# A change to a kernel

A Trainium2 kernel in raw Bass. Each change is traced through the code before it is run; then its result is given, and at the end why.

## The inputs

From the reference program:

~~~python
D_MODEL = 2048
BATCH = 1
SEQ = 256
DEPTH = 1
MEM_LEN = 256
HEAD_DIM = 128
DIFF_HEADS = 8
DIFF_HALF = HEAD_DIM // 2
DIFF_WIDTH = DIFF_HEADS * HEAD_DIM
MOBA_HEADS = 8
MOBA_WIDTH = MOBA_HEADS * HEAD_DIM
D_MIX = DIFF_WIDTH + MOBA_WIDTH
IN_COLS = 3 * DIFF_WIDTH + 3 * MOBA_WIDTH + D_MIX
MOBA_BLOCK = 256
MOBA_TOPK = 3
MOBA_Q_CHUNK = 32
DENSE_Q_BLOCK = 128
MEM_HEADS = 4
MEM_WIDTH = MEM_HEADS * HEAD_DIM
EPS = 1e-6
SPLITS = [DIFF_WIDTH, 2 * DIFF_WIDTH, 3 * DIFF_WIDTH,
          3 * DIFF_WIDTH + MOBA_WIDTH, 3 * DIFF_WIDTH + 2 * MOBA_WIDTH,
          3 * DIFF_WIDTH + 3 * MOBA_WIDTH]
kernel_name = "hybrid_diffattn_moba_gated_memxattn"
_drawn_inputs = setup_inputs
def setup_inputs(seed: int = 0) -> dict:
    key = jax.random.key(seed)
    ks = jax.random.split(key, 16)
    f32 = jnp.float32
    def w(k, shape, fan_in):
        return jax.random.normal(k, shape, f32) * fan_in ** -0.5
    def gain(k, shape):
        return 1.0 + 0.02 * jax.random.normal(k, shape, f32)
    return {
        "x": jax.random.normal(ks[0], (BATCH, SEQ, D_MODEL), f32),
        "mem": jax.random.normal(ks[1], (BATCH, MEM_LEN, D_MODEL), f32),
        "norm_mix_g": gain(ks[2], (DEPTH, D_MODEL)),
        "w_in": w(ks[3], (DEPTH, D_MODEL, IN_COLS), D_MODEL),
        "lambda_q1": 0.1 * jax.random.normal(ks[4], (DEPTH, DIFF_HALF), f32),
        "lambda_k1": 0.1 * jax.random.normal(ks[5], (DEPTH, DIFF_HALF), f32),
        "lambda_q2": 0.1 * jax.random.normal(ks[6], (DEPTH, DIFF_HALF), f32),
        "lambda_k2": 0.1 * jax.random.normal(ks[7], (DEPTH, DIFF_HALF), f32),
        "subln_g": gain(ks[8], (DEPTH, HEAD_DIM)),
        "w_out": w(ks[9], (DEPTH, D_MIX, D_MODEL), D_MIX),
        "norm_mem_g": gain(ks[10], (DEPTH, D_MODEL)),
        "mem_norm_g": gain(ks[11], (DEPTH, D_MODEL)),
        "w_q_mem": w(ks[12], (DEPTH, D_MODEL, MEM_WIDTH), D_MODEL),
        "w_kv_mem": w(ks[13], (DEPTH, D_MODEL, 2 * MEM_WIDTH), D_MODEL),
        "w_o_mem": w(ks[14], (DEPTH, MEM_WIDTH, D_MODEL), MEM_WIDTH),
        "final_g": gain(ks[15], (D_MODEL,)),
    }
def setup_inputs(seed=0):
    import zlib
    import numpy as np
    out = dict(_drawn_inputs(seed))
    spreads = {}
    factors = {'norm_mix_g': 4.109,
     'lambda_k1': 5.593,
     'lambda_q2': 5.852,
     'subln_g': 8.0,
     'norm_mem_g': 8.0,
     'mem_norm_g': 8.0,
     'final_g': 2.744}
    for name, (base, spread) in spreads.items():
        noise = np.random.default_rng([zlib.crc32(name.encode()), seed]).standard_normal(out[name].shape)
        drawn = base * np.exp(spread * noise) if base else spread * noise
        out[name] = __import__('jax').numpy.asarray(drawn.astype(out[name].dtype))
    for name, factor in factors.items():
        out[name] = (out[name] * factor).astype(out[name].dtype)
    return out
~~~

## The kernel

This version passes the check below. Parts that the changes do not touch are left out, as marked.

~~~python
from contextlib import ExitStack
import concourse.bass as bass
from concourse import mybir
F32 = mybir.dt.float32
F32R = mybir.dt.float32r
I32 = mybir.dt.int32
U16 = mybir.dt.uint16
ACT = mybir.ActivationFunctionType
ALU = mybir.AluOpType
AX = mybir.AxisListType
P = 128
SEQ = 256
DM = 2048
NT = SEQ // P
KO = DM // P
COLS = 512
GK = 4
NG = KO // GK
HEADS = 8
PAIRS = 2 * HEADS // 2
# ... lines 21 to 23 left out
SPLITS = 4
RAW = 8
EPS = 1e-6
# ... lines 27 to 30 left out
RSQRT_SEED = float(0x5F3759DF)
# ... lines 32 to 34 left out
        self.name, self.maps, self.scale, self.first_pair = name, maps, scale, first_pair
# ... lines 36 to 38 left out
TAIL = ([("out", 0, g) for g in range(3)] + [("out", 1, g) for g in range(3)]
        + [("out", 0, 3), ("out", 1, 3)] + [("out", 2, g) for g in range(4)] + [("km", 0, g) for g in range(3)]
        + [("out", 3, g) for g in range(4)] + [("km", 0, 3)] + [("qm", 0, g) for g in range(4)]
        + [("vm", 0, g) for g in range(4)])
WO_HALF0 = 2 * len(TAIL)
TAIL_GROUP0 = PAIRS * 2 * NG
TAIL_HALF0 = 2 * TAIL_GROUP0
STREAM = [(what, n, g, hf) for what, n, g in TAIL for hf in range(2)] + [
    ("wo", n, 0, hf) for n in range(4) for hf in range(2)]
BLOCKS = (("x", 0, 4), ("x", 1, 6), ("x", 2, 4), ("x", 3, 6))
TURNS = (("mem", 0), ("mem", 1), ("mem", 2), ("mem", 3), ("x1", 0), ("x1", 1), ("x1", 2), ("x1", 3))
TURN_SPLIT = ((12, 13), (14, 15), (16, 17), (20, 21), (23, 24), (27, 28), (33, 34), (39, 39))
# ... lines 51 to 60 stand in the diff
P_TURN_AT = (10, 11)
MEM_LOAD_AT = 14
class Slots:
    def __init__(self, values, y, yT_made, yT):
# ... lines 65 to 68 left out
def done_at(what, n, g):
    return TAIL_HALF0 + 2 * (TAIL.index((what, n, g)) + 1)
def wait(engine, semaphore, value):
    if isinstance(value, int) and value <= 0:
        return
    engine.wait_ge(semaphore, value)
def program(nc, x, mem, norm_mix_g, w_in, lambda_q1, lambda_k1, lambda_q2, lambda_k2,
            subln_g, w_out, norm_mem_g, mem_norm_g, w_q_mem, w_kv_mem, w_o_mem, final_g, out):
    with ExitStack() as ctx:
        def sbuf(name, shape, dtype=F32):
            return ctx.enter_context(nc.sbuf_tensor(name, shape, dtype))
        def sem(name):
            return ctx.enter_context(nc.semaphore(name))
        w_raw = sbuf("w_raw", [P, RAW, GK // 2, COLS])
        w_hi = sbuf("w_hi", [P, SPLITS, GK // 2, COLS], F32R)
        w_lo = sbuf("w_lo", [P, SPLITS, GK // 2, COLS], F32R)
# ... lines 85 to 89 left out
        cT_lo = sbuf("cT_lo", [P, GK, SEQ], F32R)
        xs = sbuf("xs", [P, NT, DM])
# ... lines 92 to 109 left out
        final_gs = w_raw[:, 0:2].rearrange("p h k n -> p (h k n)")
# ... lines 111 to 121 left out
        qkT_sb, at = carve(pool, 0, 4, SEQ)
        gate_sb, at = carve(pool, at, NT, 2 * P)
        sig_sb, at = carve(pool, at, NT, 2 * P)
        prob_sb, at = carve(pool, at, 2, 2, SEQ + P)
        y_sb, at = carve(pool, at, NT, 2 * P)
        junk, at = carve(pool, at, COLS)
# ... lines 128 to 132 left out
        qm_sb, at = carve(pool, 0, NT, COLS)
        km_sb, at = carve(pool, at, NT, COLS)
        vm_sb = qm_sb
        qmT_sb, at = carve(pool, at, 4, SEQ)
        kmT_sb, at = carve(pool, at, 4, SEQ)
# ... lines 138 to 141 left out
        pm_sb, at = carve(mem_flat, 0, NT, 4, SEQ)
        pmT_sb, at = carve(mem_flat, at, NT, 4, 2, P)
        pm_planes, _ = carve(pool, 0, NT, 2, COLS)
        pm_planesT, _ = carve(pool, 4 * COLS, NT, 2, COLS)
        result = mems
        prob_planes, at = carve(mem_flat, 0, 2, SEQ + P)
        prob_planes = prob_planes.bitcast(U16)
        probT_planes, at = carve(mem_flat, at, 2, SEQ + P)
        probT_planes = probT_planes.bitcast(U16)
        qk_planes, at = carve(mem_flat, at, NT, COLS)
        qk_planes = qk_planes.bitcast(U16)
        qkT_planes, at = carve(mem_flat, at, NT, COLS)
        qkT_planes = qkT_planes.bitcast(U16)
        y_planes, at = carve(mem_flat, at, NT, 2 * P)
# ... lines 156 to 165 left out
        def columns(start, *shape):
            return carve(small, start, *shape)
        x_sq, at = columns(0, NT)
        x_ms, at = columns(at, NT)
        r_x, at = columns(at, NT)
        neg_r_x, at = columns(at, NT)
# ... lines 172 to 174 left out
        newton, at = columns(at, 4)
        neg_max, at = columns(at, 2, 2, 2)
        exp_sum, at = columns(at, 2, 2, 2)
        inv_sum1, at = columns(at, 2, 2)
        mix, at = columns(at, 2, 2)
        inv_sum0, at = columns(at, 2, 2)
        inv_sq, at = columns(at, 2, 2)
        o_sq, at = columns(at, 2, 2)
        o_ms, at = columns(at, 2, 2)
        r_o, at = columns(at, 2, 2)
        y_scale, at = columns(at, 2, 2)
        lam_dot, at = columns(at, 2)
        lam_exp, at = columns(at, 2)
        neg_lam, at = columns(at, 1)
        mem_sq4, at = columns(at, NT, 4)
        mem_sq, at = columns(at, NT)
        sub_gain, at = columns(at, 1)
        warm, at = columns(at, 1)
        x1_tot, at = columns(at, NT)
        x2_tot, at = columns(at, NT)
        mem_ms, at = columns(at, NT)
        r_mem, at = columns(at, NT)
        x1_sq, at = columns(at, NT, 4)
        x1_ms, at = columns(at, NT)
        r_x1, at = columns(at, NT)
        q_scale, at = columns(at, NT)
        neg_max_m, at = columns(at, NT, 4)
        sum_m, at = columns(at, NT, 4)
        inv_sum_m, at = columns(at, NT, 4)
        x2_sq, at = columns(at, NT, 5)
# ... lines 205 to 210 stand in the diff
        x_loaded = [sem(f"x_loaded{n}") for n in range(len(X_PARTS))]
        mem_loaded = sem("mem_loaded")
        mix_gain_loaded = sem("mix_gain_loaded")
        gains_loaded = sem("gains_loaded")
        warm_ready = sem("warm_ready")
# ... lines 216 to 221 left out
        lo_made = sem("lo_made")
        half_done = sem("half_done")
# ... lines 224 to 282 left out
        r_x1_steps = sem("r_x1_steps")
        q_scale_ready = sem("q_scale_ready")
        qm_ready = sem("qm_ready")
        qmT_made = sem("qmT_made")
# ... lines 287 to 293 stand in the diff
        inv_m_ready = sem("inv_m_ready")
        pm_ready = sem("pm_ready")
        pm_planes_ready = sem("pm_planes_ready")
        pm_turned = [[sem(f"pm_turned{t}{g}") for g in range(2)] for t in range(NT)]
        pmT_ready = sem("pmT_ready")
        omT_made = sem("omT_made")
        omT_hi_ready = sem("omT_hi_ready")
        omT_ready = sem("omT_ready")
        wo_done = sem("wo_done")
# ... lines 303 to 308 stand in the diff
        out_stored = sem("out_stored")
        rows = "(h k p) n -> h p k n"
        in_slabs = w_in[0].rearrange("(h k p) (s c) -> h p k s c", k=GK // 2, p=P, c=HEADS * P)
        tail_groups = {"out": w_out[0].rearrange(rows, k=GK // 2, p=P),
                       "qm": w_q_mem[0].rearrange(rows, k=GK // 2, p=P),
                       "km": w_kv_mem[0].rearrange(rows, k=GK // 2, p=P),
                       "vm": w_kv_mem[0].rearrange(rows, k=GK // 2, p=P),
                       "wo": w_o_mem[0].rearrange(rows, k=GK // 2, p=P)}
# ... lines 317 to 326 left out
        def merged_rows(b):
            source, n = TURNS[b]
            return mems[:, :, n * COLS:(n + 1) * COLS] if source == "mem" else block_planes[b % 2]
        def turn_operands(b, k):
            source, n = TURNS[b]
            rows_k = merged_rows(b)[:, :, k * P:(k + 1) * P]
            if source == "x1":
                his, los, at_k = qm_rows(n, k // 2)
                hi, lo = his[:, at_k + k % 2], los[:, at_k + k % 2]
            else:
                hi, lo = aT_hi[:, GK * n + k], aT_lo[:, GK * n + k]
# ... lines 338 to 343 stand in the diff
            SLABS = {("diff", 0): (0, 1), ("diff", 1): (2, 6), ("moba", 0): (3, 4), ("moba", 1): (5, 7)}
            def load_pair_half(kind, pair, local, n):
                wait(sp, lo_made, PAIR_HALVES * pair + n - RAW + 1)
                for part, slab in enumerate(SLABS[kind.name, n // (2 * NG)]):
                    sp.dma_start(w_raw[:, n % RAW, :, part * 2 * P:(part + 1) * 2 * P],
                                 in_slabs[n % (2 * NG)][:, :, slab, bass.ds(2 * P * local, 2 * P)]
                                 ).then_inc(half_loaded[n % RAW], 16)
            def load_x(n):
                a, b = X_PARTS[n]
                sp.dma_start(xs[:, :, a:b], x_tiles[:, :, a:b]).then_inc(x_loaded[n], 16)
            def turn_probabilities(a, u):
                sp.wait_ge(planes_ready, 2 * a + u + 1)
# ... lines 356 to 358 left out
            def turn_qk(a, t):
                sp.wait_ge(qk_planes_ready, 2 * a + t + 1)
# ... lines 361 to 363 left out
            def turn_y(a):
                sp.wait_ge(y_planes_ready, a + 1)
# ... lines 366 to 377 left out
            for n in range(PAIR_HALVES):
# ... lines 379 to 381 left out
                if n == 5:
# ... lines 383 to 385 left out
                    sp.dma_start(gains[2 * KO:2 * KO + 1, :], subln_g).then_inc(gains_loaded, 16)
                if n == 6:
                    for i, vec in enumerate((lambda_q1, lambda_k1, lambda_q2, lambda_k2)):
                        sp.dma_start(lam_in[:, i], vec[0].partition_broadcast(P)).then_inc(lam_loaded, 16)
# ... lines 390 to 400 left out
            for i, (what, n, g, hf) in enumerate(STREAM):
                first_col = n * COLS + (COLS if what == "vm" else 0)
                sp.wait_ge(lo_made, TAIL_HALF0 + i - RAW + 1)
# ... lines 404 to 408 left out
                for b in range(len(TURNS)):
                    for t in range(NT):
                        if i == TURN_SPLIT[b][t] + 9:
                            sp.wait_ge(turn_planes, NT * b + t + 1)
# ... lines 413 to 416 left out
                for t in range(NT):
                    if i == KM_TURN[t] + 9:
                        sp.wait_ge(km_planes_ready, t + 1)
                        sp.dma_start_transpose(km_planesT[:, t].bitcast(U16).rearrange("p (i q) -> p i q", q=P),
                                               km_planes[:, t].bitcast(U16)).then_inc(km_turned[t], 16)
                if i == PM_TURN_AT:
                    for t in range(NT):
                        for g in range(2):
                            sp.wait_ge(pm_planes_ready, 2 * t + g + 1)
                            sp.dma_start_transpose(pm_planesT[:, t, g].bitcast(U16)
                                                   .rearrange("p (i q) -> p i q", q=P),
                                                   pm_planes[:, t, g].bitcast(U16)).then_inc(pm_turned[t][g], 16)
                if i == MEM_LOAD_AT:
                    sp.wait_ge(probT_ready, 2 * PAIRS)
                    sp.dma_start(mems[:, :, :], mem_tiles).then_inc(mem_loaded, 16)
            sp.wait_ge(lo_made, TAIL_HALF0 + WO_HALF0 + 2)
# ... lines 433 to 443 stand in the diff
            pool_e.memset(ident[:, :], 0.0).then_inc(ident_ready, 1)
            pool_e.memset(warm, 0.0).then_inc(warm_ready, 1)
            pool_e.iota(dist[:, :], pattern=[[1, SEQ]], base=-P, channel_multiplier=-1,
# ... lines 447 to 453 left out
            for h in range(HEADS):
                for kind in range(2):
                    pool_e.memset(slopes[:, kind * HEADS + h:kind * HEADS + h + 1],
# ... lines 457 to 462 stand in the diff
                    pe.wait_ge(first_lo, 1)
                else:
                    wait(pe, lo_made, half + 1)
                for k in range(GK // 2):
                    if first_half and k == 1:
                        pe.wait_ge(lo_made, 1)
                    for t in range(NT):
                        tok = slice(t * P, (t + 1) * P)
                        acc = ps[:, banks[t], :]
                        pe.matmul(acc, hi[:, k0 + k, tok], w_hi[:, slot, k], start=first and k == 0, stop=False)
# ... lines 473 to 475 left out
                m.then_inc(half_done, 1)
# ... lines 477 to 521 left out
            def attend_values(n, a, slots):
                if n == slots.values:
                    pe.wait_ge(v_ready, 2 * a + 2)
                    for u in range(2):
                        pe.wait_ge(probT_ready, 2 * a + u + 1)
                        head = slice(u * P, (u + 1) * P)
# ... lines 528 to 596 left out
            for w, (what, n, g) in enumerate(TAIL):
                if (what, n, g) == ("out", 0, 0):
                    pe.wait_ge(qk_planes_ready, 2 * PAIRS)
                    pe.wait_ge(yT_ready, PAIRS - 1)
                if (what, n, g) == ("out", 1, 0):
                    pe.wait_ge(v_ready, 2 * PAIRS)
# ... lines 603 to 608 left out
                if what == "vm" and g == 0:
                    pe.wait_ge(x1_ready, NT * 4)
                if what == "qm":
                    pe.wait_ge(turn_lo, 2 * (TURNS.index(("x1", g)) + 1))
                for hf in range(2):
                    if (what, n, g, hf) == ("out", 0, 3, 1):
                        pe.wait_ge(yT_ready, PAIRS)
                    if what == "qm":
                        hi, lo, k0 = qm_rows(g, hf)
# ... lines 618 to 623 stand in the diff
                        attend_values(2 * w + hf, PAIRS - 1, LAST)
                    if (what, n, g, hf) == ("vm", 0, 0, 0):
                        transpose_queries()
# ... lines 627 to 639 stand in the diff
                tok = slice(t * P, (t + 1) * P)
                acc = ps[:, bank, 0:width]
                before = [b for _, _, b in WO_PIECES[0]]
                if t == 1 and bank in before:
                    pe.wait_ge(x2_ready, before.index(bank) + 1)
                if piece == 0:
                    pe.wait_ge(omT_hi_ready, t + 1)
                def split_rows(h):
                    half = 2 * (col // COLS) + h // 2
                    cols = slice(col % COLS, col % COLS + width)
                    if half < SPLITS:
                        return wo_hi[:, half, h % 2, cols], wo_lo[:, half, h % 2, cols]
                    return w_hi[:, half % SPLITS, h % 2, cols], w_lo[:, half % SPLITS, h % 2, cols]
                for h in range(4):
                    if t == 0 and h % 2 == 0:
                        pe.wait_ge(lo_made, TAIL_HALF0 + WO_HALF0 + 2 * piece + h // 2 + 1)
                    hi, lo = split_rows(h)
                    pe.matmul(acc, cT_hi[:, h, tok], hi, start=h == 0, stop=False)
                    pe.matmul(acc, cT_hi[:, h, tok], lo, start=False, stop=False)
                if piece == 0:
                    pe.wait_ge(omT_ready, t + 1)
# ... lines 661 to 667 stand in the diff
                project_output(0, piece)
            for piece in range(len(WO_PIECES[1])):
                project_output(1, piece)
        @block.scalar
        def _(act):
            def split_hi(half, i, turn, tail=False):
                act.wait_ge(half_loaded[i % RAW], 32 * (turn + i // RAW + 1))
                raw = w_raw[:, i % RAW]
                if tail and i in range(WO_HALF0, WO_HALF0 + SPLITS):
                    act.activation(wo_hi[:, i - WO_HALF0], raw, ACT.Copy).then_inc(hi_made, 1)
                    return
                behind = 2 * SPLITS if tail and i >= WO_HALF0 else SPLITS
                wait(act, half_done, half - behind + 1)
                if isinstance(half, int) and half == 0:
                    act.activation(w_hi[:, 0, 0], raw[:, 0], ACT.Copy).then_inc(first_hi, 1)
                    act.activation(w_hi[:, 0, 1], raw[:, 1], ACT.Copy).then_inc(hi_made, 1)
                    return
                act.activation(w_hi[:, i % SPLITS], raw, ACT.Copy).then_inc(hi_made, 1)
            def block_hi_bank(b, i):
# ... lines 687 to 689 left out
                for k in (2 * i, 2 * i + 1):
                    into = cT_hi[:, k] if source == "x1" else aT_hi[:, GK * n + k]
                    gain = first_gain + GK * n + k
                    m = act.activation(into, ps[:, bank + i, (k % 2) * SEQ:(k % 2 + 1) * SEQ], ACT.Identity,
                                       scale=gainsT[:, gain:gain + 1])
                m.then_inc(block_hi, 1)
            def split_turn(b, t):
                source, n = TURNS[b]
                cols = slice(n * COLS, (n + 1) * COLS)
                if source == "mem":
                    if b == 0 and t == 0:
                        act.wait_ge(mem_loaded, 16)
                    act.activation(junk[:, :], mems[:, t, cols], ACT.Square,
                                   accum_out=mem_sq4[:, t, n:n + 1]).then_inc(mem_summed, 1)
# ... lines 704 to 715 left out
            def turn_out_hi(b):
                source, n = TURNS[b]
                act.wait_ge(turn_merged, NT * (b + 1))
                if source == "x1" and n >= 2:
                    act.wait_ge(half_done, done_at("out", 3, 3))
                for k in range(GK):
                    rows_k, hi, _, gain = turn_operands(b, k)
# ... lines 723 to 725 left out
            def chunk_b_out(a, t):
                gate = ps[:, 2 + t, 2 * P:4 * P]
                act.activation(sig_sb[:, t], gate, ACT.Exp, scale=neg_r_x[:, t:t + 1])
                act.activation(gate_sb[:, t], gate, ACT.Identity, scale=r_x[:, t:t + 1]).then_inc(gate_ready, 1)
# ... lines 730 to 779 left out
            def exponentials(a, u, kind):
                act.wait_ge(max_ready, 2 * a + u + 1)
                for c in range(kind.maps):
                    for t in (1, 0):
                        cols = slice(0, SEQ) if t == 1 else slice(SEQ, SEQ + P)
                        m = act.activation(prob_sb[:, u, c, cols], prob_sb[:, u, c, cols], ACT.Exp,
                                           bias=neg_max[:, u, t, c:c + 1], accum_out=exp_sum[:, c, u, t:t + 1])
# ... lines 787 to 835 left out
            act.wait_ge(warm_ready, 1)
            act.activation(warm, warm, ACT.Exp).then_inc(warm_ready, 1)
# ... lines 838 to 845 left out
            for n in range(PAIR_HALVES):
# ... lines 847 to 853 left out
                if n in (4, 5):
                    act.activation(junk_row, xs[:, n - 4, :], ACT.Square,
                                   accum_out=x_sq[:, n - 4:n - 3]).then_inc(x_summed, 1)
# ... lines 857 to 867 left out
            for i in range(2 * len(TAIL)):
# ... lines 869 to 884 left out
                if i in (31, 35, 36, 41):
                    n = {31: 0, 35: 1, 36: 2, 41: 3}[i]
                    act.wait_ge(x1_ready, NT * (n + 1))
                    for t in range(NT):
                        m = act.activation(junk[:, :], xs[:, t, n * COLS:(n + 1) * COLS], ACT.Square,
                                           accum_out=x1_sq[:, t, n:n + 1])
                        m.then_inc(x1_summed, 1)
                        act.wait_ge(x1_summed, NT * n + t + 1)
                if i == 48:
                    act.wait_ge(half_done, done_at("qm", 0, 3))
                    act.wait_ge(q_scale_ready, 1)
                    act.wait_ge(km_turned[1], 16)
                    act.activation(qm_sb[:, 1], ps[:, 7, :], ACT.Identity, scale=q_scale[:, 1:2]
                                   ).then_inc(qm_ready, 1)
                if i == 49:
                    act.wait_ge(qmT_made, 1)
                    act.activation(qmT_sb[:, 0:2].rearrange("p h s -> p (h s)"), ps[:, 4, :], ACT.Copy
                                   ).then_inc(qmT_ready, 1)
                if i == 41:
                    act.wait_ge(half_done, done_at("km", 0, 3))
# ... lines 905 to 911 stand in the diff
                            m = act.activation(pm_sb[:, t, h],
                                               ps[:, (4, 0)[t] + h // 2, (h % 2) * SEQ:(h % 2 + 1) * SEQ],
                                               ACT.Exp, bias=neg_max_m[:, t, h:h + 1], accum_out=sum_m[:, t, h:h + 1])
                        m.then_inc(exp_m_ready, 1)
            for i in range(WO_HALF0 + 2, WO_HALF0 + SPLITS):
# ... lines 917 to 944 stand in the diff
        def _(dve):
            def split_lo(half, i, tail=False):
                over_yT = tail and i in range(WO_HALF0, WO_HALF0 + SPLITS)
                hi = wo_hi[:, i - WO_HALF0] if over_yT else w_hi[:, i % SPLITS]
                lo = wo_lo[:, i - WO_HALF0] if over_yT else w_lo[:, i % SPLITS]
                if isinstance(half, int) and half == 0:
                    dve.wait_ge(first_hi, 1)
                    dve.tensor_tensor(lo[:, 0], w_raw[:, 0, 0], hi[:, 0].bitcast(F32), ALU.subtract
                                      ).then_inc(first_lo, 1)
                    dve.wait_ge(hi_made, 1)
                    dve.tensor_tensor(lo[:, 1], w_raw[:, 0, 1], hi[:, 1].bitcast(F32), ALU.subtract
                                      ).then_inc(lo_made, 1)
                    return
                dve.wait_ge(hi_made, half + 1)
                dve.tensor_tensor(lo, w_raw[:, i % RAW], hi.bitcast(F32), ALU.subtract).then_inc(lo_made, 1)
            def block_lo_bank(b, i):
# ... lines 961 to 963 left out
                for k in (2 * i, 2 * i + 1):
                    hi, lo = (cT_hi[:, k], cT_lo[:, k]) if source == "x1" else \
# ... lines 966 to 977 left out
            def turn_out_lo(b):
                first = 2 * b
                for k in range(GK):
                    rows_k, hi, lo, gain = turn_operands(b, k)
# ... lines 982 to 986 left out
            def rsqrt(y, a, scratch, steps, done):
                dve.tensor_scalar(y.bitcast(I32), a.bitcast(I32), -0.5, RSQRT_SEED, ALU.mult, ALU.add
                                  ).then_inc(steps, 1)
                for i in range(3):
                    dve.wait_ge(steps, done + 3 * i + 1)
                    dve.scalar_tensor_tensor(scratch, a, -0.5, y, ALU.mult, ALU.mult).then_inc(steps, 1)
                    dve.wait_ge(steps, done + 3 * i + 2)
                    dve.tensor_tensor(scratch, scratch, y, ALU.mult).then_inc(steps, 1)
                    dve.wait_ge(steps, done + 3 * i + 3)
                    dve.scalar_tensor_tensor(y, scratch, 1.5, y, ALU.add, ALU.mult).then_inc(steps, 1)
                dve.wait_ge(steps, done + RSQRT_STEPS)
            def silu_piece(a, i):
                t, half = i // 2, slice((i % 2) * P, (i % 2 + 1) * P)
                dve.wait_ge(gate_ready, 2 * a + t + 1)
                s, gate = sig_sb[:, t, half], gate_sb[:, t, half]
                dve.tensor_scalar(s, s, 1.0, None, ALU.add).then_inc(silu_steps, 1)
                dve.wait_ge(silu_steps, 12 * a + 3 * i + 1)
                dve.reciprocal(s, s).then_inc(silu_steps, 1)
                dve.wait_ge(silu_steps, 12 * a + 3 * i + 2)
                dve.tensor_tensor(gate, gate, s, ALU.mult).then_inc(silu_steps, 1)
            def attend_scores(n, a, kind):
# ... lines 1008 to 1018 left out
                if n in (14, 15):
# ... lines 1020 to 1025 left out
                    for t, cols, d in ((0, slice(SEQ, SEQ + P), slice(P, SEQ)), (1, slice(0, SEQ), slice(0, SEQ))):
                        bias = alibi[:, u, d].unsqueeze(1).to_broadcast([P, kind.maps, cols.stop - cols.start])
                        dve.scalar_tensor_tensor(prob_sb[:, u, 0:kind.maps, cols], banks[:, :, cols], r[:, t:t + 1],
                                                 bias, ALU.mult, ALU.add).then_inc(logits_ready, 1)
                    dve.wait_ge(logits_ready, 6 * a + 3 * u + 1)
                    dve.scalar_tensor_tensor(tile0, banks[:, :, SEQ + P:2 * SEQ], r[:, 0:1], tile0,
                                             ALU.mult, ALU.add).then_inc(logits_ready, 1)
# ... lines 1033 to 1037 left out
            def attend_values(n, a, kind, slots):
# ... lines 1039 to 1075 left out
                if n == slots.y:
                    dve.wait_ge(pv_made, 2 * a + 2)
                    dve.wait_ge(silu_steps, 12 * a + 12)
                    for u in range(2):
                        for t in range(NT):
                            head = slice(u * P, (u + 1) * P)
# ... lines 1082 to 1085 left out
                if n == slots.yT:
                    gain = sub_gain[:, 0:1] if kind.diff else 1.0
                    yT = yT_sb if slots.yT_made is None else ps[:, 6, :].rearrange("p (u s) -> p u s", s=SEQ)
                    hi = yT_hi[:, bass.ds(2 * a, 2), :]
                    lo = yT_lo[:, bass.ds(2 * a, 2), :]
# ... lines 1091 to 1098 left out
            def split_memory_probabilities(t):
                dve.wait_ge(exp_m_ready, t + 1)
                dve.reciprocal(inv_sum_m[:, t], sum_m[:, t]).then_inc(inv_m_ready, 1)
                dve.wait_ge(inv_m_ready, t + 1)
                dve.tensor_tensor(pm_sb[:, t], pm_sb[:, t], inv_sum_m[:, t].unsqueeze(2).to_broadcast([P, 4, SEQ]),
                                  ALU.mult).then_inc(pm_ready, 1)
                dve.wait_ge(pm_ready, t + 1)
                for g in range(2):
                    rows_g = pm_sb[:, t, 2 * g:2 * g + 2].rearrange("p h k -> p (h k)")
                    dve.tensor_copy(pm_planes[:, t, g].bitcast(U16).rearrange("p (h c) -> p h c", h=2),
                                    rows_g.bitcast(U16).rearrange("p (c h) -> p h c", h=2)
                                    ).then_inc(pm_planes_ready, 1)
            def merge_memory_probabilities(t):
                for g in range(2):
                    dve.wait_ge(pm_turned[t][g], 16)
                    into = pmT_sb[:, t, 2 * g:2 * g + 2].rearrange("p h b q -> p (h b q)")
                    dve.tensor_copy(into.bitcast(U16).rearrange("p (i q h) -> p h i q", q=P, h=2),
                                    pm_planesT[:, t, g].bitcast(U16).rearrange("p (h i q) -> p h i q", h=2, q=P)
                                    ).then_inc(pmT_ready, 1)
# ... lines 1118 to 1131 left out
            for n in range(PAIR_HALVES):
# ... lines 1133 to 1142 left out
                if n == 6:
# ... lines 1144 to 1146 left out
                    for kind in (DIFF, MOBA):
                        dve.tensor_scalar(r_q[kind.name], r_x, kind.scale, None, ALU.mult).then_inc(r_q_ready, 1)
                    dve.tensor_scalar(neg_r_x, r_x, -1.0, None, ALU.mult).then_inc(r_x_ready, 1)
# ... lines 1150 to 1162 left out
                if n == 11:
# ... lines 1164 to 1166 left out
                    dve.tensor_scalar(neg_lam, neg_lam, -LAM_INIT, None, ALU.add).then_inc(lam_ready, 1)
# ... lines 1168 to 1175 left out
            for i in range(2 * len(TAIL)):
# ... lines 1177 to 1184 left out
                if i in (14, 16, 24, 38):
                    n = {14: 0, 16: 1, 24: 2, 38: 3}[i]
                    dve.wait_ge(half_done, done_at("out", n, 3))
                    for t in range(NT):
                        cols = slice(n * COLS, (n + 1) * COLS)
                        dve.tensor_tensor(xs[:, t, cols], xs[:, t, cols], ps[:, 2 * (n % 2) + t, :], ALU.add
                                          ).then_inc(x1_ready, 1)
                if i == 36:
                    dve.wait_ge(mem_summed, 8)
                    dve.tensor_reduce(mem_sq, mem_sq4, axis=AX.X, op=ALU.add).then_inc(r_mem_steps, 1)
                    dve.wait_ge(r_mem_steps, 1)
                    row_rms(mem_sq, mem_ms, r_mem, r_mem_steps, 1)
                if i == 44:
                    dve.wait_ge(x1_summed, 4 * NT)
                    dve.tensor_reduce(x1_tot, x1_sq, axis=AX.X, op=ALU.add).then_inc(r_x1_steps, 1)
                    dve.wait_ge(r_x1_steps, 1)
                    row_rms(x1_tot, x1_ms, r_x1, r_x1_steps, 1)
                    dve.tensor_scalar(q_scale, r_x1, HEAD_SCALE, None, ALU.mult).then_inc(q_scale_ready, 1)
                    dve.wait_ge(q_scale_ready, 1)
                if i == 48:
                    dve.wait_ge(half_done, done_at("qm", 0, 3))
                    dve.tensor_scalar(qm_sb[:, 0], ps[:, 6, :], q_scale[:, 0:1], None, ALU.mult).then_inc(qm_ready, 1)
# ... lines 1207 to 1209 left out
                if i == 41:
                    dve.wait_ge(half_done, done_at("km", 0, 3))
                    dve.tensor_scalar(km_sb[:, 0], ps[:, 4, :], r_mem[:, 0:1], None, ALU.mult).then_inc(km_ready, 1)
                if i == 47:
                    for t in range(NT):
                        dve.wait_ge(km_turned[t], 16)
                        dve.tensor_copy(kmT_sb[:, :, t * P:(t + 1) * P].bitcast(U16)
# ... lines 1217 to 1242 stand in the diff
                    split_lo(TAIL_HALF0 + i, i, True)
            for i in range(WO_HALF0 + SPLITS + 2, WO_HALF0 + 2 * SPLITS):
                split_lo(TAIL_HALF0 + i, i, True)
            dve.wait_ge(final_g_loaded, 16)
            pieces = 0
            for t in range(NT):
                column = slice(t, t + 1)
                last = len(WO_PIECES[t]) - 1
                for n, (col, width, bank) in enumerate(WO_PIECES[t]):
                    pieces += 1
                    dve.wait_ge(wo_done, pieces)
                    cols = slice(col, col + width)
# ... lines 1255 to 1289 stand in the diff
    import numpy as np
    import concourse.bacc as bacc
    from concourse.bass_utils import run_bass_kernel_spmd as run
    nc = bacc.Bacc("TRN2", target_bir_lowering=False, num_devices=1)
# ... lines 1294 to 1302 left out
~~~

## The check

Each version is built for the chip and then run in the instruction-level simulator with its race detector on. The run must end, and the outputs must be finite and agree with the reference within bounds. A version can fail by a data race, a semaphore race, a deadlock, NaN or inf, wrong values, a read of memory that it has not written, or a refusal by the build. The simulator fills memory that was never written with NaN and refuses most reads of bytes that still belong to an earlier tile.

## Change 1, to the kernel above

~~~diff
--- before.py
+++ after.py
@@ -51,10 +51,14 @@
 TURN_MERGE = (15, 18, 20, 26, 27, 31, 36, 42)
 TURN_OUT = (19, 22, 25, 29, 30, 32, 40, 43)
 KM_TURN = (44, 45)
-PM_TURN_AT = 62
+PM_TURN_AT = 60
 WO_PIECES = (((0, 512, 2), (512, 512, 3), (1024, 512, 4), (1536, 512, 5)),
              ((0, 512, 0), (512, 512, 1), (1024, 512, 6), (1536, 256, 7), (1792, 256, 2)))
 X_PARTS = ((0, 256), (256, 512), (512, 1024), (1024, 1536), (1536, 2048))
+LAST_PIECE = (1, len(WO_PIECES[1]) - 1)
+OUT_DVE = (slice(0, 256), slice(256, 768))
+OUT_ACT = (slice(768, 1280), slice(1280, WO_PIECES[1][-1][0]))
+OUT_LAST = slice(WO_PIECES[1][-1][0], DM)
 WARM_UP = (5, 4, 2)
 QK_TURN_AT = 1
 Y_TURN_AT = 6
@@ -205,6 +209,8 @@
         x2_base, at = columns(at, NT)
         x2_ms, at = columns(at, NT)
         x2_half, at = columns(at, NT)
+        x2_base_half, at = columns(at, NT)
+        x2_root, at = columns(at, NT)
         r_x2, at = columns(at, NT)
         assert at <= 160
         ps = ctx.enter_context(nc.psum_tensor("ps", [P, 8, COLS], F32))
@@ -287,7 +293,8 @@
         qmT_ready = sem("qmT_ready")
         km_ready = sem("km_ready")
         kmT_ready = sem("kmT_ready")
-        vm_ready = sem("vm_ready")
+        vm_ready = [sem("vm_ready_dve"), sem("vm_ready_act")]
+        vm_first_done = sem("vm_first_done")
         scores_m_made = sem("scores_m_made")
         max_m_ready = sem("max_m_ready")
         exp_m_ready = sem("exp_m_ready")
@@ -303,6 +310,8 @@
         x2_ready = sem("x2_ready")
         x2_summed = sem("x2_summed")
         x2_gained = sem("x2_gained")
+        x2_last_summed = sem("x2_last_summed")
+        x2_root_ready = sem("x2_root_ready")
         r_x2_steps = sem("r_x2_steps")
         r_x2_ready = sem("r_x2_ready")
         out_ready = [sem("out_ready_dve"), sem("out_ready_act")]
@@ -338,6 +347,8 @@
             gain = {"x1": KO, "mem": 2 * KO}[source] + GK * n + k
             by_tile = "p (t q) -> p t q"
             return rows_k, hi.rearrange(by_tile, q=P), lo.rearrange(by_tile, q=P), gainsT[:, gain:gain + 1]
+        def omT_banks(t):
+            return ps[:, 4:8, 0:P] if t == 0 else ps[:, 1, :].rearrange("p (h q) -> p h q", q=P)
         block = ctx.enter_context(nc.Block())
         @block.sync
         def _(sp):
@@ -433,11 +444,11 @@
             sp.dma_start(final_gs, final_g.partition_broadcast(P)).then_inc(final_g_loaded, 16)
             sp.wait_ge(out_ready[0], 1)
             sp.dma_start(out_tiles[:, 0, :], result[:, 0, :]).then_inc(out_stored, 16)
-            for i, (q, engine) in enumerate(((0, 0), (2, 1), (1, 0), (3, 1))):
-                sp.wait_ge(out_ready[engine], (2, 1, 3, 2)[i])
-                cols = slice(q * COLS, (q + 1) * COLS)
+            for cols, engine, count in ((OUT_DVE[0], 0, 2), (OUT_ACT[0], 1, 1), (OUT_DVE[1], 0, 3),
+                                        (OUT_ACT[1], 1, 2), (OUT_LAST, 0, 4)):
+                sp.wait_ge(out_ready[engine], count)
                 sp.dma_start(out_tiles[:, 1, cols], result[:, 1, cols]).then_inc(out_stored, 16)
-            sp.wait_ge(out_stored, 16 * 5)
+            sp.wait_ge(out_stored, 16 * 6)
         CONSTS = 2 + 2 * HEADS
         @block.gpsimd
         def _(pool_e):
@@ -457,6 +468,16 @@
                                   2.0 ** (-8.0 * (h + 1) / HEADS)).then_inc(consts_ready, 1)
         @block.tensor
         def _(pe):
+            def last_values_half(half, slot, hi, lo, k0):
+                pe.wait_ge(lo_made, half + 1)
+                for t in range(NT):
+                    tok = slice(t * P, (t + 1) * P)
+                    acc = ps[:, 2 + t, :]
+                    for k in range(GK // 2):
+                        pe.matmul(acc, hi[:, k0 + k, tok], w_hi[:, slot, k], start=False, stop=False)
+                        pe.matmul(acc, hi[:, k0 + k, tok], w_lo[:, slot, k], start=False, stop=False)
+                        m = pe.matmul(acc, lo[:, k0 + k, tok], w_hi[:, slot, k], start=False, stop=k == GK // 2 - 1)
+                    m.then_inc((vm_first_done, half_done)[t], 1)
             def half_group(half, slot, banks, hi, lo, k0, first, last):
                 first_half = isinstance(half, int) and half == 0
                 if first_half:
@@ -618,6 +639,9 @@
                     else:
                         hi, lo = operand[what]
                         k0 = g * GK + hf * (GK // 2)
+                    if (what, g, hf) == ("vm", NG - 1, 1):
+                        last_values_half(TAIL_HALF0 + 2 * w + hf, (2 * w + hf) % SPLITS, hi, lo, k0)
+                        continue
                     half_group(TAIL_HALF0 + 2 * w + hf, (2 * w + hf) % SPLITS, banks_of[what, n], hi, lo, k0,
                                g == 0 and hf == 0, g == NG - 1 and hf == 1)
                     if 2 * w + hf <= 9:
@@ -627,13 +651,19 @@
                     if (what, n, g, hf) == ("vm", 0, 0, 1):
                         memory_scores()
             def memory_output(t):
-                for h in range(4):
-                    if h % 2 == 0:
-                        pe.wait_ge(pmT_ready, 2 * t + h // 2 + 1)
-                    head = slice(h * P, (h + 1) * P)
+                pe.wait_ge(pmT_ready, 2 * t + 2)
+                if t == 0:
                     for kb in range(2):
-                        m = pe.matmul(ps[:, t, head], vm_sb[:, kb, head], pmT_sb[:, t, h, kb],
-                                      start=kb == 0, stop=kb == 1)
+                        pe.wait_ge(vm_ready[kb], 1)
+                        for h in range(4):
+                            m = pe.matmul(ps[:, 4 + h, 0:P], vm_sb[:, kb, h * P:(h + 1) * P], pmT_sb[:, 0, h, kb],
+                                          start=kb == 0, stop=kb == 1)
+                else:
+                    for h in range(4):
+                        head = slice(h * P, (h + 1) * P)
+                        for kb in range(2):
+                            m = pe.matmul(ps[:, 1, head], vm_sb[:, kb, head], pmT_sb[:, 1, h, kb],
+                                          start=kb == 0, stop=kb == 1)
                 m.then_inc(omT_made, 1)
             def project_output(t, piece):
                 col, width, bank = WO_PIECES[t][piece]
@@ -661,7 +691,6 @@
                 for h in range(4):
                     m = pe.matmul(acc, cT_lo[:, h, tok], split_rows(h)[0], start=False, stop=h == 3)
                 m.then_inc(wo_done, 1)
-            pe.wait_ge(vm_ready, NT)
             for t in range(NT):
                 memory_output(t)
             for piece in range(len(WO_PIECES[0])):
@@ -905,7 +934,7 @@
                     act.wait_ge(r_mem_steps, 2 + RSQRT_STEPS)
                     act.activation(km_sb[:, 1], ps[:, 5, :], ACT.Identity, scale=r_mem[:, 1:2]
                                    ).then_inc(km_ready, 1)
-                if i == 52:
+                if i == 51:
                     for t in range(NT):
                         act.wait_ge(max_m_ready, t + 1)
                         for h in range(4):
@@ -917,28 +946,34 @@
                 split_hi(TAIL_HALF0 + i, i, 2 * PAIRS, True)
             act.wait_ge(half_done, done_at("vm", 0, 3))
             act.wait_ge(pmT_ready, 2)
-            act.activation(vm_sb[:, 1], ps[:, 3, :], ACT.Identity, scale=r_mem[:, 1:2]).then_inc(vm_ready, 1)
+            act.activation(vm_sb[:, 1], ps[:, 3, :], ACT.Identity, scale=r_mem[:, 1:2]).then_inc(vm_ready[1], 1)
             split_hi(TAIL_HALF0 + WO_HALF0 + SPLITS, WO_HALF0 + SPLITS, 2 * PAIRS, True)
-            split_hi(TAIL_HALF0 + WO_HALF0 + SPLITS + 1, WO_HALF0 + SPLITS + 1, 2 * PAIRS, True)
             for t in range(NT):
                 act.wait_ge(omT_made, t + 1)
                 act.activation(cT_hi[:, :, t * P:(t + 1) * P],
-                               ps[:, t, :].rearrange("p (h q) -> p h q", q=P), ACT.Copy
-                               ).then_inc(omT_hi_ready, 1)
-                i = WO_HALF0 + SPLITS + 2 + t
-                split_hi(TAIL_HALF0 + i, i, 2 * PAIRS, True)
+                               omT_banks(t), ACT.Copy).then_inc(omT_hi_ready, 1)
+                for i in ((1, 2), (3,))[t]:
+                    split_hi(TAIL_HALF0 + WO_HALF0 + SPLITS + i, WO_HALF0 + SPLITS + i, 2 * PAIRS, True)
+            act.wait_ge(warm_ready, 2)
+            act.activation(warm, warm, ACT.Sqrt).then_inc(warm_ready, 1)
             pieces = 0
             for t in range(NT):
+                column = slice(t, t + 1)
                 for n, (col, width, _) in enumerate(WO_PIECES[t]):
+                    if (t, n) == LAST_PIECE:
+                        act.wait_ge(x2_last_summed, 1)
+                        continue
                     pieces += 1
                     act.wait_ge(x2_ready, pieces)
                     act.activation(junk[:, 0:width], xs[:, t, col:col + width], ACT.Square,
                                    accum_out=x2_sq[:, t, n:n + 1]).then_inc(x2_summed, 1)
                     act.wait_ge(x2_summed, pieces)
+                act.wait_ge(r_x2_steps, 6 * t + 2)
+                act.activation(x2_root[:, column], x2_sq[:, t, n:n + 1], ACT.Sqrt, scale=1.0 / DM,
+                               bias=x2_base[:, column]).then_inc(x2_root_ready, 1)
             act.wait_ge(x2_gained, pieces)
             act.wait_ge(r_x2_ready, NT)
-            for q in (2, 3):
-                cols = slice(q * COLS, (q + 1) * COLS)
+            for cols in OUT_ACT:
                 act.activation(result[:, 1, cols], result[:, 1, cols], ACT.Identity,
                                scale=r_x2[:, 1:2]).then_inc(out_ready[1], 1)
         @block.vector
@@ -1217,26 +1252,25 @@
                                         .rearrange("p i (q h) -> p h i q", h=2),
                                         km_planesT[:, t].bitcast(U16).rearrange("p (h i q) -> p h i q", h=2, q=P)
                                         ).then_inc(kmT_ready, 1)
-                if i == 52:
-                    for t in range(NT):
-                        split_memory_probabilities(t)
                 if i == 51:
                     for t in range(NT):
                         dve.wait_ge(scores_m_made, t + 1)
                         banks = ps[:, (4, 0)[t]:(4, 0)[t] + 2, :].rearrange("p b (h k) -> p (b h) k", k=SEQ)
                         dve.tensor_reduce(neg_max_m[:, t], banks, axis=AX.X, op=ALU.max, negate=True
                                           ).then_inc(max_m_ready, 1)
-            merge_memory_probabilities(0)
+                    for t in range(NT):
+                        split_memory_probabilities(t)
+                if i in (54, 55):
+                    merge_memory_probabilities(i - 54)
+            dve.wait_ge(vm_first_done, 1)
+            dve.tensor_scalar(vm_sb[:, 0], ps[:, 2, :], r_mem[:, 0:1], None, ALU.mult).then_inc(vm_ready[0], 1)
             split_lo(TAIL_HALF0 + WO_HALF0 + 2, WO_HALF0 + 2, True)
-            dve.wait_ge(half_done, done_at("vm", 0, 3))
-            dve.tensor_scalar(vm_sb[:, 0], ps[:, 2, :], r_mem[:, 0:1], None, ALU.mult).then_inc(vm_ready, 1)
-            merge_memory_probabilities(1)
             split_lo(TAIL_HALF0 + WO_HALF0 + 3, WO_HALF0 + 3, True)
             split_lo(TAIL_HALF0 + WO_HALF0 + SPLITS, WO_HALF0 + SPLITS, True)
             for t in range(NT):
                 dve.wait_ge(omT_hi_ready, t + 1)
                 tok = slice(t * P, (t + 1) * P)
-                dve.tensor_tensor(cT_lo[:, :, tok], ps[:, t, :].rearrange("p (h q) -> p h q", q=P),
+                dve.tensor_tensor(cT_lo[:, :, tok], omT_banks(t),
                                   cT_hi[:, :, tok].bitcast(F32), ALU.subtract).then_inc(omT_ready, 1)
                 if t == 0:
                     i = WO_HALF0 + SPLITS + 1
@@ -1255,35 +1289,43 @@
                     dve.tensor_tensor(xs[:, t, cols], xs[:, t, cols], ps[:, bank, 0:width], ALU.add
                                       ).then_inc(x2_ready, 1)
                     dve.wait_ge(x2_ready, pieces)
+                    if (t, n) == LAST_PIECE:
+                        dve.scalar_tensor_tensor(result[:, t, cols], xs[:, t, cols], 1.0, xs[:, t, cols],
+                                                 ALU.mult, ALU.mult, accum_out=x2_sq[:, t, n:n + 1]
+                                                 ).then_inc(x2_last_summed, 1)
+                        continue
                     dve.tensor_tensor(result[:, t, cols], xs[:, t, cols], final_gs[:, cols], ALU.mult
                                       ).then_inc(x2_gained, 1)
                     if n == last - 1:
                         dve.wait_ge(x2_summed, pieces)
                         dve.tensor_reduce(x2_tot[:, column], x2_sq[:, t, 0:last], axis=AX.X, op=ALU.add
                                           ).then_inc(r_x2_steps, 1)
-                        dve.wait_ge(r_x2_steps, 9 * t + 1)
+                        dve.wait_ge(r_x2_steps, 6 * t + 1)
                         dve.tensor_scalar(x2_base[:, column], x2_tot[:, column], 1.0 / DM, EPS, ALU.mult, ALU.add
                                           ).then_inc(r_x2_steps, 1)
-                a, half, y, s = x2_ms[:, column], x2_half[:, column], r_x2[:, column], newton[:, column]
-                dve.wait_ge(r_x2_steps, 9 * t + 2)
-                dve.wait_ge(x2_summed, pieces)
-                dve.tensor_scalar(a, x2_sq[:, t, last:last + 1], 1.0 / DM, x2_base[:, column], ALU.mult, ALU.add
-                                  ).then_inc(r_x2_steps, 1)
-                dve.wait_ge(r_x2_steps, 9 * t + 3)
-                dve.tensor_scalar(half, a, -0.5, None, ALU.mult)
-                dve.tensor_scalar(y.bitcast(I32), a.bitcast(I32), -0.5, RSQRT_SEED, ALU.mult, ALU.add
-                                  ).then_inc(r_x2_steps, 1)
-                for i in range(3):
-                    dve.wait_ge(r_x2_steps, 9 * t + 4 + 2 * i)
-                    dve.scalar_tensor_tensor(s, half, y, y, ALU.mult, ALU.mult).then_inc(r_x2_steps, 1)
-                    dve.wait_ge(r_x2_steps, 9 * t + 5 + 2 * i)
-                    dve.scalar_tensor_tensor(y, s, 1.5, y, ALU.add, ALU.mult
-                                             ).then_inc(r_x2_steps if i < 2 else r_x2_ready, 1)
+                        dve.tensor_scalar(x2_base_half[:, column], x2_tot[:, column], -0.5 / DM, -0.5 * EPS,
+                                          ALU.mult, ALU.add).then_inc(r_x2_steps, 1)
+                half, y, s = x2_half[:, column], r_x2[:, column], newton[:, column]
+                dve.wait_ge(r_x2_steps, 6 * t + 3)
+                if (t, last) == LAST_PIECE:
+                    dve.wait_ge(x2_last_summed, 1)
+                else:
+                    dve.wait_ge(x2_summed, pieces)
+                dve.tensor_scalar(half, x2_sq[:, t, last:last + 1], -0.5 / DM, x2_base_half[:, column],
+                                  ALU.mult, ALU.add).then_inc(r_x2_steps, 1)
+                dve.wait_ge(x2_root_ready, t + 1)
+                dve.reciprocal(y, x2_root[:, column]).then_inc(r_x2_steps, 1)
+                dve.wait_ge(r_x2_steps, 6 * t + 5)
+                dve.scalar_tensor_tensor(s, half, y, y, ALU.mult, ALU.mult).then_inc(r_x2_steps, 1)
+                dve.wait_ge(r_x2_steps, 6 * t + 6)
+                dve.scalar_tensor_tensor(y, s, 1.5, y, ALU.add, ALU.mult).then_inc(r_x2_ready, 1)
                 dve.wait_ge(r_x2_ready, t + 1)
-                dve.wait_ge(x2_gained, pieces)
-                for cols in (slice(0, DM),) if t == 0 else (slice(0, COLS), slice(COLS, 2 * COLS)):
+                dve.wait_ge(x2_gained, pieces - t)
+                for cols in (slice(0, DM),) if t == 0 else OUT_DVE:
                     dve.tensor_scalar(result[:, t, cols], result[:, t, cols], y, None, ALU.mult
                                       ).then_inc(out_ready[0], 1)
+            dve.scalar_tensor_tensor(result[:, 1, OUT_LAST], xs[:, 1, OUT_LAST], r_x2[:, 1:2], final_gs[:, OUT_LAST],
+                                     ALU.mult, ALU.mult).then_inc(out_ready[0], 1)
 _INS = ["x", "mem", "norm_mix_g", "w_in", "lambda_q1", "lambda_k1", "lambda_q2", "lambda_k2",
         "subln_g", "w_out", "norm_mem_g", "mem_norm_g", "w_q_mem", "w_kv_mem", "w_o_mem", "final_g"]
 def kernel(**inputs):
~~~

### Trace

1. Hunks in order.
   - Constants: `PM_TURN_AT` 62 to 60, plus `LAST_PIECE` = (1, 4), `OUT_DVE`, `OUT_ACT`, `OUT_LAST`.
   - `small`: four new columns, `x2_base_half` and `x2_root`.
   - Semaphores: `vm_ready` becomes a pair; `vm_first_done`, `x2_last_summed`, `x2_root_ready` are new.
   - `omT_banks`: t=0 is banks 4 to 7, t=1 is bank 1.
   - SP: five stores of row tile 1, final count 16*6.
   - PE: `last_values_half`, a `continue`, `memory_output` reordered, the `vm_ready` wait moved.
   - ACT: exponentials at 51 instead of 52, `split_hi` order, Sqrt, `OUT_ACT`.
   - DVE: probability split at 51, merges at 54 and 55, `vm_sb` earlier, new rsqrt chain, `OUT_LAST`.

2. Indices. TAIL has 3+3+2+4+3+4+1+4+4 = 28 groups, so halves 0..55 and `WO_HALF0` = 56; `vm` is halves 48..55. Write T for `TAIL_HALF0`. The `small` columns named in print sum to 145 with the new four; the three unseen lines have 15 left under `assert at <= 160`. Those lines appear to hold only the `r_q` scales, a few columns, so the sum fits. The slices 0:256, 256:768, 768:1280, 1280:1792, 1792:2048 cover row tile 1 exactly once.

3. Do the moved probability steps deadlock? DVE at 51 waits `scores_m_made` 1 and 2, made by PE after half 49. It then waits `exp_m_ready`, which ACT makes at 51 after `max_m_ready`. If ACT split half 51 after those exponentials while DVE split it before its maximum, a cycle would exist. The printed end of ACT's loop body is the exponential block, followed directly by `for i in range(WO_HALF0 + 2, ...)`, so the split stands ahead of it. No cycle there.

4. The merges at 54 and 55 wait `pm_turned`, which SP issues at stream index 60. SP's own wait there is `lo_made` >= T+60-8+1 = T+53, that is half 52, split by DVE before iteration 54. At 62 the wait would have been T+55, half 54; moving to 60 matches the move of the merges. SP's other printed turns end at 45+9 = 54. Index 61 needs T+54, 62 needs T+55, 63 needs T+56; none is needed for the merges. This ends without a cycle.

5. Overlays. `pm_planesT` starts at pool 2048, over `qmT_sb` and `kmT_sb`. Could the first transpose land while PE still reads them for t=1 scores? SP waits only `pm_planes_ready` 1. DVE runs the whole maximum loop, including `wait_ge(scores_m_made, 2)`, before the first split, so that first plane already lies behind both score tiles. Closed.

6. `pm_planes[:, 0]` is pool 0..1024, which is all of `vm_sb`. DVE writes `vm_sb[:, 0]` after both merges, hence after all four `pm_turned`. ACT writes `vm_sb[:, 1]` after `pmT_ready` >= 2, which both t=0 merges raise, each after its `pm_turned`. Safe.

7. `last_values_half`: four... the row tile t=0 runs six matmuls into bank 2 and raises `vm_first_done`; t=1 runs six into bank 3 and raises `half_done` once, so T+56 is still reached. The Trainium skill's TensorE page states that matmuls complete in program order, so `half_done` covers the reads of both tiles. DVE reads bank 2 while PE writes bank 3, and different banks do not collide. The `continue` skips only work for halves up to 9 and for `vm` group 0. Stop flags fall on k=1.

8. `memory_output(0)` writes banks 4 to 7. Banks 4 and 5 held scores, read by DVE's maximum and ACT's Exp; `pmT_ready` 2 follows both. Banks 6 and 7 held `qm`, read into `qm_sb` before the queries were transposed and scored. Each head has its own bank, so kb outermost cannot let one head's `start` clear another's bits. `vm_ready[0]` and `vm_ready[1]` precede the reads and also free banks 2 and 3. `memory_output(1)` uses bank 1 after `pmT_ready` 4; its heads close one after another, so later clears do no harm.

9. Reads of `omT_banks(0)` have shape [P, 4, P] like `cT_hi[:, :, tok]`. PE at piece 0 of tile 0 waits `omT_hi_ready` 1 and `omT_ready` 1, so banks 4 and 5 are free for pieces 2 and 3, and 6 and 7 for tile 1. For tile 1 the waits at 2 cover bank 1 before piece 1; bank 2's reuse waits `x2_ready` 1.

10. Weight splits. ACT's order stays 58, 59, 60, 61, 62, 63; DVE's is the same. Half 60 waits `half_done` T+53, the last user of slot 0; 63 waits T+56. DVE at t=1 waits `omT_hi_ready` 2, behind ACT's 61 and 62, whose loads need at most `lo_made` T+55. No cycle; removing DVE's wait on `half_done` costs nothing, since `w_lo` slots follow `hi_made`.

11. Final counts. For tile 0, `r_x2_steps` goes 1 total, 2 base, 3 base half, 4 half, 5 reciprocal, 6 s; tile 1 adds 6, matching every `6 * t` wait. ACT's Sqrt waits 6t+2, so `x2_base` is written. `x2_summed` reaches 8; DVE waits 3, 4 and 8. `x2_gained` reaches 8; DVE waits 4-0 and 9-1, ACT 8. At (1, 4) DVE raises `x2_last_summed`, and both ACT and DVE wait 1 before reading `x2_sq[:, 1, 4:5]`.

12. Could Sqrt and Newton be wrong? The root is sqrt(last/DM + base), y its reciprocal, half = -0.5 times the mean square including -0.5*EPS, and y*(1.5 + half*y*y) is the correct step. The wait at 6t+5 orders `half` too, and 6t+6 orders s. `warm` is 1 after Exp, so its Sqrt is finite, and `warm_ready` 2 comes from that Exp.

13. `scalar_tensor_tensor` with `accum_out` has both tensors equal to `xs`, legal in SBUF. That the accumulator adds rather than follows `op1` is not stated in the Trainium skill for this instruction; no printed line uses it otherwise. Its scratch output into `result[:, 1, 1792:2048]` lies over `pmT_sb`, last read before `wo_done`, and the final write to those columns follows `x2_last_summed`.

14. Stores: `out_ready[0]` is 1, 2, 3, 4 and `out_ready[1]` is 1, 2, each matching its slice; six stores give 96.

15. Weighing. No fault was found. The riskiest new access is `memory_output(0)` into banks 4 to 7, closed by `pe.wait_ge(pmT_ready, 2 * t + 2)` and, for later reuse, by `pe.wait_ge(omT_ready, t + 1)`. The residue is the accumulator of step 13 and unseen lines. The forecast is that the version passes.

Verdict before the run: it passes the check (chance of passing: 87 in 100).

### Result

The version passed the check. It also gave the right result on a Trainium2 chip.

## Why change 1 passed

A near version failed with a data race:

~~~text
RaceCondition: Single-core race (core 0)
WRITE(pool) without proper synchronization with prior op READ(pool) that updates pm_turned01 to 16, but this WRITE only waited on pm_turned01 >= 0. The prior op is SDMA packets on HWDGE queue of SP (qSPDynamicHW) engines 0,1,2,3,4,5,6,7,8,9,10,11,12,13,14,15 (#449 on engine 0).
Prior Instruction I-883 :  SP DmaTransposeAnt wait:S[pm_planes_ready]>=2 out=[dt.uint16@pool_set+5120:[[9216, 128], [128, 8], [1, 128]]] in=[dt.uint16@pool_set+1024:[[9216, 128], [1, 1024]]] tile_src_rows=16 tile_src_cols=128  update:S[pm_turned01]+=16
[cut]
~~~

From that version to this one:

~~~diff
--- before.py
+++ after.py
@@ -946,4 +946,5 @@
                 split_hi(TAIL_HALF0 + i, i, 2 * PAIRS, True)
             act.wait_ge(half_done, done_at("vm", 0, 3))
+            act.wait_ge(pmT_ready, 2)
             act.activation(vm_sb[:, 1], ps[:, 3, :], ACT.Identity, scale=r_mem[:, 1:2]).then_inc(vm_ready[1], 1)
             split_hi(TAIL_HALF0 + WO_HALF0 + SPLITS, WO_HALF0 + SPLITS, 2 * PAIRS, True)
~~~

The place that the near version breaks is ACT's write of `vm_sb[:, 1]`. `vm_sb` is `qm_sb` at pool 0, so `vm_sb[:, 1]` covers fp32 columns 512 to 1023, exactly `pm_planes[:, 0, 1]`. SP's transpose for t=0, g=1 reads those bytes.

The near version lacks only `act.wait_ge(pmT_ready, 2)`. Its message names that transpose: the input starts at uint16 element 1024, which is fp32 column 512, and updates `pm_turned01`. The cut message does not name the writer. The one line that differs stands on ACT's queue directly before the write of `vm_sb[:, 1]`, which overlaps exactly the bytes that this transpose reads, so the writer is this ACT write. The rule comes from the message: a compute write needs a proven wait on SP's earlier DMA read of the same bytes.

In this version DVE's merge waits `pm_turned[0][0]` and `pm_turned[0][1]`, raising `pmT_ready` after each. The value 2 therefore proves both t=0 transposes complete. The remaining wait, `act.wait_ge(half_done, done_at("vm", 0, 3))`, covers matmuls. It does not prove the transposes finished: the last `vm` half needs its low split, and the loops likely run two splits ahead, as the following splits begin at `WO_HALF0 + 2`, so that split can precede the merge at 54.

DVE's own write of `vm_sb[:, 0]` stands after both merges on its queue. The Trainium skill gives the full DMA count of 16 as the proof of completion.

The trace in hindsight. The forecast was right. Step 6 decided it: it found that `pm_planes[:, 0]` covers `vm_sb` and closed ACT's write with `pmT_ready` >= 2, the line missing in the near version. Step 15 named `memory_output(0)` as riskiest, while the near version shows a neighbouring access to be the fragile one.

Steps 3 and 4 rested on left-out loop lines for where the splits stand, and step 2 guessed three unseen column lines; the pass settles the build and the absence of a deadlock. Step 13 left open how `accum_out` accumulates; the right result, on the chip too, settles it for this instruction.

To carry over. When a buffer reuses the bytes that a DMA transpose reads, check that each engine writing it waits on something that follows that transpose's full count; a wait on matmul completion may not prove it.
